# A change to a kernel

A Trainium2 kernel in raw Bass. Each change is traced through the code before it is run; then its result is given, and at the end why.

## The inputs

From the reference program:

~~~python
D_MODEL = 1024
BATCH = 1
SEQ = 256
DEPTH = 2
GRID_W = 64
CTX_LEN = 256
N_EVEN = (DEPTH + 1) // 2
N_ODD = DEPTH // 2
RMS_EPS = 1e-6
POOL_WIDTH = D_MODEL // 2
POOL_WINDOWS = (2, 4, 8, 16)
POOL_GROUP = POOL_WIDTH // len(POOL_WINDOWS)
HG_WIDTH = D_MODEL // 2
HG_HEAD_DIM = 128
HG_HEADS = HG_WIDTH // HG_HEAD_DIM
HG_CHUNK = 64
AB_IN = POOL_WIDTH + 5 * HG_WIDTH
AB_MIX = POOL_WIDTH + HG_WIDTH
ATT_HEAD_DIM = 128
ATT_HEADS = D_MODEL // ATT_HEAD_DIM
ATT_KV_HEADS = 2
ATT_GROUP = ATT_HEADS // ATT_KV_HEADS
ATT_IN = (ATT_HEADS + 2 * ATT_KV_HEADS) * ATT_HEAD_DIM
Q_BLOCK = 128
ROPE_THETA = 10000.0
FFN_HIDDEN = ((8 * D_MODEL + 3 * 256 - 1) // (3 * 256)) * 256
F32 = jnp.float32
CHUNK = 64
D_PLE = 256
N_EVEN_2 = (DEPTH + 1) // 2
N_ODD_2 = DEPTH // 2
D_FF = 2816
A_HEADS = 8
A_KV_HEADS = 2
A_GROUP = A_HEADS // A_KV_HEADS
A_HEAD_DIM = 64
A_WIDTH = A_HEADS * A_HEAD_DIM
A_KV_WIDTH = A_KV_HEADS * A_HEAD_DIM
A_WINDOW = 128
B_WIDTH = 512
B_BLOCKS = 8
def setup_inputs(seed=0):
    out = dict(first_inputs(seed))
    for name, value in second_inputs(seed + 1).items():
        if name != "x":
            out[name + "_2"] = value
    return out
def setup_inputs(seed=0):
    import zlib
    import numpy as np
    out = dict(_drawn_inputs(seed))
    spreads = {}
    factors = {'norm_g': 3.676,
     'hg_lower': 8.0,
     'hg_onorm_g': 8.0,
     'att_qnorm_g': 8.0,
     'att_knorm_g': 8.0,
     'ple_bg_2': 8.0,
     'a_sinks_2': 8.0,
     'b_conv_b_2': 4.898,
     'b_ba_2': 64.0,
     'b_bx_2': 45.448,
     'c_norm_g_2': 25.493}
    for name, (base, spread) in spreads.items():
        noise = np.random.default_rng([zlib.crc32(name.encode()), seed]).standard_normal(out[name].shape)
        drawn = base * np.exp(spread * noise) if base else spread * noise
        out[name] = jnp.asarray(drawn.astype(out[name].dtype))
    for name, factor in factors.items():
        out[name] = (out[name] * factor).astype(out[name].dtype)
    return out
~~~

## The kernel

This version passes the check below. Parts that the changes do not touch are left out, as marked.

~~~python
from contextlib import ExitStack
import numpy as np
import concourse.bass as bass
from concourse import mybir
F32 = mybir.dt.float32
U8 = mybir.dt.uint8
ALU = mybir.AluOpType
ACT = mybir.ActivationFunctionType
AX = mybir.AxisListType
P = 128
D = 1024
DT = D // P
T = 256
T2 = 2 * T
CTX, LAT, BOTH = slice(0, T), slice(T, T2), slice(0, T2)
CHUNK_COLS = 2048
SLOTS = 6
FF = 2816
FF_STEPS = FF // 256
FF_CHUNKS = 3 * FF_STEPS
RMS_EPS = 1e-6
LN_EPS = 1e-5
ALPHA2 = 2.0
ALPHA = ALPHA2 ** 0.5
HEADS = 4
LEVELS = 7
NCH = T2 // P
STAGES = [("ada0", 24), ("mix0_in", 12), ("mix0_out", 4), ("ffn0_lat", FF_CHUNKS), ("ffn0_ctx", FF_CHUNKS),
# ... lines 29 to 31 left out
START, _n = {}, 0
for _name, _count in STAGES:
    START[_name] = _n
    _n += _count
N_USES = _n
N_CHUNKS = N_USES - FF_CHUNKS
SMALL = {}
# ... lines 39 to 46 left out
SMALL_COLS = _at
G_MIX, SH_MIX, G_MIXOUT, G_FFN, SH_FFN, G_FFNOUT = range(6)
class Signals:
    def __init__(self, nc, stack, counts):
        self.nc, self.stack, self.counts = nc, stack, counts
        self.sems, self.raised, self.marks = {}, {}, {}
    def __getitem__(self, name):
        if name not in self.sems:
            self.sems[name] = self.stack.enter_context(self.nc.semaphore(name))
        return self.sems[name]
    def mark(self, name, key=None, by=1):
        self.raised[name] = self.raised.get(name, 0) + by
        self.marks[name, key] = self.raised[name]
        return by
    def at(self, name, key=None):
        return 1 if self.counts is None else self.counts[name, key]
class Order:
    def __init__(self, sem):
        self.sem, self.n = sem, 0
    def step(self):
        self.n += 1
        return 1
def bc(ap, shape):
    return ap.broadcast_to(shape)
def build(nc, stream, small, xt, consts, masks, extra, out, counts=None, stop=None, dbg=None):
    with ExitStack() as stack:
        sb = lambda name, shape, dt=F32: stack.enter_context(nc.sbuf_tensor(name, shape, dt))
        S = Signals(nc, stack, counts)
        ring = sb("ring", [P, SLOTS, CHUNK_COLS])
        X = sb("X", [P, DT, T2])
        H = sb("H", [P, DT, T2])
        SQ = sb("SQ", [P, DT, T2])
        RI = sb("RI", [P, T2])
        SM = sb("SM", [P, SMALL_COLS])
        CO = sb("CO", [P, 4 * P])
        M8 = sb("M8", [P, 2 * LEVELS * 256], U8)
        ARENA_COLS = 24832
        AR = sb("AR", [P, ARENA_COLS])
        CS = sb("CS", [P, DT, 2])
        MOD = sb("MOD", [P, 48, 2])
        GV = sb("GV", [P, 6, DT, 2])
        EPS = sb("EPS", [P, 3])
        TMP = sb("TMP", [P, 64])
        ZERO = sb("ZERO", [P, P])
        PS = stack.enter_context(nc.psum_tensor("PS", [P, 8, 512], F32))
        IDENT, ONES, ROPE, CAUSAL = (CO[:, i * P:(i + 1) * P] for i in range(4))
        sm = lambda name: SM[:, SMALL[name]]
        mod_of = lambda kind, k, s: GV[:, kind, k, s:s + 1]
        STREAM = {0: LAT, 1: CTX}
        arrived = [S[f"chunk_arrived_{i}"] for i in range(SLOTS)]
        multiplied = S["chunk_multiplied"]
        ffn_silu = S["ffn_silu"]
        ffn_gated = S["ffn_gated"]
        FFN_INDEX = {n: i for i, n in enumerate(k for k, _ in STAGES if k.startswith("ffn"))}
        def arena(at, *shape):
            n = int(np.prod(shape))
            assert at + n <= ARENA_COLS
            v = AR[:, at:at + n]
            if len(shape) == 1:
                return v
            names = "abcd"[:len(shape)]
            return v.rearrange(f"p ({' '.join(names)}) -> p {' '.join(names)}",
                               **{c: s for c, s in zip(names, shape)})
        MASKS = H.rearrange("p a b -> p (a b)")[:, 0:2 * LEVELS * 256]
        GATE = arena(22784, 2, 512)
        GATED = arena(23808, 2, 2, T)
        def need_chunk(eng, n):
            eng.wait_ge(arrived[n % SLOTS], 16 * (n // SLOTS + 1))
        def need_product(eng, n):
            eng.wait_ge(multiplied, n + 1)
        def pe_chunk_tokens_move(pe, n, x, cols, bank, width):
            need_chunk(pe, n)
            for j in range(2):
                o = PS[:, bank + j, 0:width] if width == T2 else PS[:, bank, j * T:(j + 1) * T]
                for k in range(DT):
                    ins = pe.matmul(o, ring[:, n % SLOTS, k * 256 + j * P:k * 256 + (j + 1) * P],
                                    x[:, k, cols], start=(k == 0), stop=(k == DT - 1))
            ins.then_inc(multiplied, 1)
        def pe_chunk_tokens_stay(pe, n, x, first, tiles, bank):
            need_chunk(pe, n)
            for t in range(tiles):
                for k in range(DT):
                    ins = pe.matmul(PS[:, bank + t // 2, (t % 2) * 256:(t % 2 + 1) * 256],
                                    x[:, k, first + t * P:first + (t + 1) * P],
                                    ring[:, n % SLOTS, k * 256:(k + 1) * 256],
                                    start=(k == 0), stop=(k == DT - 1))
            ins.then_inc(multiplied, 1)
        def pe_sum_features(pe, tag, src, width, bank=7):
            for k, a in enumerate(src):
                ins = pe.matmul(PS[:, bank, 0:width], ONES, a, start=(k == 0), stop=(k == len(src) - 1))
            ins.then_inc(S["feature_sums"], S.mark("feature_sums", tag))
        def pe_norm(pe, tag, cols):
            pe.wait_ge(S["squares"], S.at("squares", tag))
            pe_sum_features(pe, tag, [SQ[:, k, cols] for k in range(DT)], cols.stop - cols.start)
        def pe_ada(pe, layer):
            n0 = START[f"ada{layer}"]
            with pe.Fori(0, 24 // SLOTS) as r:
                for j in range(SLOTS):
                    pe.wait_ge(arrived[(n0 + j) % SLOTS], r * 16 + 16 * ((n0 + j) // SLOTS + 1))
                    for i in range(2):
                        for k in range(DT):
                            w = ring[:, (n0 + j) % SLOTS, k * 256 + i * P:k * 256 + (i + 1) * P]
                            ins = pe.matmul(PS[:, 6, bass.ds(r * (4 * SLOTS) + (4 * j + 2 * i), 2)], w, CS[:, k, :],
                                            start=(k == 0), stop=(k == DT - 1), skip_group_check=True)
                    ins.then_inc(multiplied, 1)
        def pe_ffn(pe, tag, x, cols):
            n0, c = START[tag], FFN_INDEX[tag]
            g0 = c * FF_STEPS
            def gate_up(d, na, more):
                for half, n in ((0, na), (1, na + 1)):
                    pe.wait_ge(arrived[n % SLOTS], more(16) + 16 * (n // SLOTS + 1))
                    for j in range(2):
                        for k in range(DT):
                            ins = pe.matmul(PS[:, 4 + 2 * d + half, j * T:(j + 1) * T],
                                            ring[:, n % SLOTS, k * 256 + j * P:k * 256 + (j + 1) * P],
                                            x[:, k, cols], start=(k == 0), stop=(k == DT - 1))
                    ins.then_inc(multiplied, 1)
            def down(d, n, last, more):
                pe.wait_ge(arrived[n % SLOTS], more(16) + 16 * (n // SLOTS + 1))
                for f in range(2):
                    for m in range(DT):
                        ins = pe.matmul(PS[:, m // 2, (m % 2) * T:(m % 2 + 1) * T],
                                        ring[:, n % SLOTS, f * D + m * P:f * D + (m + 1) * P],
                                        GATED[:, d, f, :], start=False, stop=(last and f == 1), skip_group_check=True)
                ins.then_inc(multiplied, 1)
            flat = lambda v: 0
            for b in range(4):
                pe.matmul(PS[:, b, 0:2], ZERO[:, :], ZERO[:, 0:2], start=True, stop=False, skip_group_check=True)
            gate_up(0, n0, flat)
            with pe.Fori(0, (FF_STEPS - 1) // 2) as r:
                for it in (1, 2):
                    more = lambda v: r * v
                    na = n0 + 3 * it - 1
                    gate_up(it % 2, na, more)
                    pe.wait_ge(ffn_gated, r * 2 + (g0 + it))
                    down((it - 1) % 2, na + 2, False, more)
            pe.wait_ge(ffn_gated, g0 + FF_STEPS)
            down((FF_STEPS - 1) % 2, n0 + FF_CHUNKS - 1, True, flat)
        def sp_load(sp, n, i, wait, slot):
            if wait is not None:
                sp.wait_ge(multiplied, wait)
            src = stream[bass.ds(i, 1), :, :].rearrange("o p n -> p (o n)")
            sp.dma_start(ring[:, slot, :], src).then_inc(arrived[slot], 16)
        def sp_stream(sp, first, count, shift):
            n = first
            while n < first + count and (n < SLOTS or (first + count - n) % SLOTS or n % SLOTS):
                sp_load(sp, n, n - shift, n + 1 - SLOTS if n >= SLOTS else None, n % SLOTS)
                n += 1
            rounds = (first + count - n) // SLOTS
            if rounds:
                with sp.Fori(0, rounds) as r:
                    for j in range(SLOTS):
                        sp_load(sp, n + j, r * SLOTS + (n + j - shift), r * SLOTS + (n + j + 1 - SLOTS), j)
        def act_rinv(act, order, tag, width, of, eps, bank=7):
            act.wait_ge(S["feature_sums"], S.at("feature_sums", tag))
            act.activation(RI[:, 0:width], PS[:, bank, 0:width], ACT.Ln, scale=1.0 / of, bias=EPS[:, eps:eps + 1]).then_inc(order.sem, order.step())
            act.wait_ge(order.sem, order.n)
            act.activation(RI[:, 0:width], RI[:, 0:width], ACT.Exp, scale=-0.5).then_inc(S["rinv"], S.mark("rinv", tag))
        def act_squares(act, tag, src, cols):
            act.activation(SQ[:, :, cols], src, ACT.Square).then_inc(S["squares"], S.mark("squares", tag))
        def act_ffn(act, tag):
            n0, g0 = START[tag], FFN_INDEX[tag] * FF_STEPS
            def step(d, na, more):
                act.wait_ge(multiplied, more(3) + na + 1)
                act.activation(GATE[:, d, :], PS[:, 4 + 2 * d, :], ACT.Silu).then_inc(ffn_silu, 1)
            step(0, n0, lambda v: 0)
            with act.Fori(0, (FF_STEPS - 1) // 2) as r:
                for it in (1, 2):
                    step(it % 2, n0 + 3 * it - 1, lambda v: r * (2 * v))
        def dve_ffn(dve, tag):
            n0, g0 = START[tag], FFN_INDEX[tag] * FF_STEPS
            def step(d, silu, nb, down, more):
                dve.wait_ge(ffn_silu, more(1) + silu)
                dve.wait_ge(multiplied, more(3) + nb + 1)
                if down is not None:
                    dve.wait_ge(multiplied, more(3) + down + 1)
                dve.tensor_tensor(GATED[:, d, :, :].rearrange("p a b -> p (a b)"), GATE[:, d, :],
                                  PS[:, 5 + 2 * d, :], ALU.mult).then_inc(ffn_gated, 1)
            flat = lambda v: 0
            step(0, g0 + 1, n0 + 1, None, flat)
            step(1, g0 + 2, n0 + 3, None, flat)
            with dve.Fori(0, (FF_STEPS - 3) // 2) as r:
                for it in (2, 3):
                    step(it % 2, g0 + it + 1, n0 + 3 * it, n0 + 3 * it - 2, lambda v: r * (2 * v))
            it = FF_STEPS - 1
            step(it % 2, g0 + it + 1, n0 + 3 * it, n0 + 3 * it - 2, flat)
        def rows(lo, hi):
            return bc(RI[:, lo:hi].unsqueeze(1), [P, DT, hi - lo])
        def dve_modulate(dve, order, tag, cols, g, sh, streams):
            dve.wait_ge(S["rinv"], S.at("rinv", tag))
            dve.tensor_tensor(SQ[:, :, cols], X[:, :, cols], rows(0, cols.stop - cols.start), ALU.mult).then_inc(order.sem, order.step())
            dve.wait_ge(order.sem, order.n)
            for s in streams:
                c = STREAM[s]
                for k in range(DT):
                    ins = dve.tensor_scalar(H[:, k, c], SQ[:, k, c], mod_of(g, k, s), mod_of(sh, k, s), ALU.mult, ALU.add)
                    if s != streams[-1] or k != DT - 1:
                        ins.then_inc(order.sem, order.step())
            ins.then_inc(S["normed"], S.mark("normed", tag))
        def dve_residual(dve, order, tag, y, g, s, ri=0):
            c = STREAM[s]
            dve.wait_ge(S["rinv"], S.at("rinv", tag))
            dve.tensor_tensor(SQ[:, :, c], y, rows(ri, ri + T), ALU.mult).then_inc(order.sem, order.step())
            dve.wait_ge(order.sem, order.n)
            for k in range(DT):
                ins = dve.scalar_tensor_tensor(out=X[:, k, c], in0=SQ[:, k, c], scalar=mod_of(g, k, s), in1=X[:, k, c],
                                               op0=ALU.mult, op1=ALU.add)
                if k < DT - 1:
                    ins.then_inc(order.sem, order.step())
            ins.then_inc(S["residual"], S.mark("residual", (tag, s)))
# ... lines 257 to 271 left out
        Q = arena(0, HEADS, T2)
        GS = arena(2048, HEADS, T2)
# ... lines 274 to 276 left out
        V = arena(12288, NCH, 512)
        A = arena(14336, HEADS, T2)
        U = arena(16384, HEADS, 2, T + 32)
        KT = arena(16384 + 2304, 2, 3, 512)
        ST = arena(16384 + 2304 + 3072, 2, 3, 512)
        INVC = arena(16384 + 2304, 4, T)
        SA = arena(16384 + 2304 + 1024, 2, T + 32)
        SB = arena(16384 + 2304 + 1024 + 576, 2, T + 32)
        E2 = SQ[:, :, :].rearrange("p (s a) n -> p s (a n)", s=2)
        W2 = H[:, :, :].rearrange("p (s a) n -> p s (a n)", s=2)
        STEPS = [(lv, d) for lv in range(LEVELS) for d in range(2)]
        ORD = [[0, 1, 2, 3], [1, 0, 3, 2]]
        def halves(ap, lv, which):
            return ap.rearrange("p (n two h) -> p n two h", two=2, h=1 << lv)[:, :, which, :]
# ... lines 291 to 372 left out
        def evac0(i):
            return ("taken_vector", i) if i in (8, 9, 10, 11) else ("taken_scalar", i)
# ... lines 375 to 564 left out
        AH, AKV = 8, 2
        QR = arena(0, AH, T)
        KR = arena(2048, AKV, T2)
        VV = arena(3072, NCH, AKV * P)
        RN = arena(4096, 6, T2)
        COS, SIN = arena(7168, T), arena(7424, T)
        RT = arena(7680, 2, T)
        PR = arena(8192, 2, T2)
        PT = arena(9216, 2, NCH, T)
        CAT1 = arena(11264, AH, T)
        NEGMAX, PSUM_OF, RECIP = (arena(13312 + 16 * i, 16) for i in range(3))
        UNITS = 2 * AH
        ROPE_BANKS = [6, 7, 0, 1, 2]
        QUERY_SCALE = float(P) ** -0.5
# ... lines 579 to 598 left out
            def scores(i):
                h, tt = i // 2, i % 2
                pe.wait_ge(S["rotated"], S.at("rotated", 0))
                pe.wait_ge(S["rotated"], S.at("rotated", 1 + h // 2))
                if i >= 2:
                    pe.wait_ge(S["probs"], S.at("probs", i - 2))
                pe.matmul(PS[:, 3 + i % 2, :], QR[:, h, tt * P:(tt + 1) * P], KR[:, h // 4, :], start=True, stop=True).then_inc(S["scores"], S.mark("scores", i))
            def values(i):
                h, tt = i // 2, i % 2
                pe.wait_ge(S["probs_scaled"], S.at("probs_scaled", i))
                if i >= 2:
                    pe.wait_ge(S["probs_turned"], S.at("probs_turned", i - 2))
                for st in range(NCH):
                    ins = pe.transpose(PS[:, 5 + i % 2, st * P:(st + 1) * P], PR[:, i % 2, st * P:(st + 1) * P], IDENT)
                ins.then_inc(S["turned"], S.mark("turned", i))
            def mix(h):
                pe.wait_ge(S["probs_turned"], S.at("probs_turned", 2 * h + 1))
                hp = h // 2
                if h % 2 == 0 and hp >= 2:
                    pe.wait_ge(S["heads_taken"], S.at("heads_taken", hp - 2))
                for st in range(NCH):
                    ins = pe.matmul(PS[:, (7, 0)[hp % 2], (h % 2) * T:(h % 2 + 1) * T], VV[:, st, (h // 4) * P:(h // 4 + 1) * P],
                                    PT[:, h % 2, st, :], start=(st == 0), stop=(st == NCH - 1))
                ins.then_inc(S["head_mixed"], S.mark("head_mixed", h))
# ... lines 623 to 649 left out
            def exps(i):
                act.wait_ge(S["neg_max"], S.at("neg_max", i))
                if i >= 2:
                    act.wait_ge(S["turned"], S.at("turned", i - 2))
                act.activation(PR[:, i % 2, :], PS[:, 3 + i % 2, :], ACT.Exp, bias=NEGMAX[:, i:i + 1],
                                      scale=QUERY_SCALE, accum_out=PSUM_OF[:, i:i + 1]).then_inc(S["probs"], S.mark("probs", i))
# ... lines 656 to 686 left out
            def maxima(i):
                dve.wait_ge(S["scores"], S.at("scores", i))
                dve.tensor_reduce(NEGMAX[:, i:i + 1], PS[:, 3 + i % 2, :], AX.X, ALU.max).then_inc(order.sem, order.step())
                dve.wait_ge(order.sem, order.n)
                dve.tensor_scalar(NEGMAX[:, i:i + 1], NEGMAX[:, i:i + 1], -QUERY_SCALE, None, ALU.mult).then_inc(S["neg_max"], S.mark("neg_max", i))
# ... lines 692 to 702 left out
        def take_heads(dve, hp):
            dve.wait_ge(S["head_mixed"], S.at("head_mixed", 2 * hp + 1))
            dve.tensor_copy(CAT1[:, 2 * hp:2 * hp + 2, :].rearrange("p a b -> p (a b)"), PS[:, (7, 0)[hp % 2], :]).then_inc(S["heads_taken"], S.mark("heads_taken", hp))
        ACC = PS[:, 0:4, :].rearrange("p b (m t) -> p (b m) t", t=T)
        XL = X[:, :, LAT]
        def pe_layernorm(pe, tag):
            pe.wait_ge(S["summed"], S.at("summed", tag))
            pe_sum_features(pe, (tag, "mean"), [X[:, k, LAT] for k in range(DT)], T)
            pe.wait_ge(S["centred"], S.at("centred", tag))
            pe_norm(pe, tag, LAT)
        def act_layernorm(act, order, tag):
            act.wait_ge(S["centred"], S.at("centred", tag))
            act_squares(act, tag, XL, LAT)
            act_rinv(act, order, tag, T, D, 1)
        def dve_layernorm(dve, order, tag, coef, g):
            dve.scalar_tensor_tensor(out=XL, in0=ACC, scalar=coef / ALPHA, in1=XL, op0=ALU.mult, op1=ALU.add).then_inc(S["summed"], S.mark("summed", tag))
            dve.wait_ge(S["feature_sums"], S.at("feature_sums", (tag, "mean")))
            mean = bc(PS[:, 7, 0:T].unsqueeze(1), [P, DT, T])
            dve.wait_ge(S["summed"], S.at("summed", tag))
            dve.scalar_tensor_tensor(out=XL, in0=mean, scalar=-1.0 / D, in1=XL, op0=ALU.mult, op1=ALU.add).then_inc(S["centred"], S.mark("centred", tag))
            dve.wait_ge(S["rinv"], S.at("rinv", tag))
            dve.tensor_tensor(SQ[:, :, LAT], XL, rows(0, T), ALU.mult).then_inc(order.sem, order.step())
            dve.wait_ge(order.sem, order.n)
            for k in range(DT):
                ins = dve.tensor_scalar(X[:, k, LAT], SQ[:, k, LAT], sm("ln_g")[:, g * 8 + k:g * 8 + k + 1],
                                        sm("ln_b")[:, g * 8 + k:g * 8 + k + 1], ALU.mult, ALU.add)
                if k < DT - 1:
                    ins.then_inc(order.sem, order.step())
            ins.then_inc(S["ln_out"], S.mark("ln_out", tag))
            dve.wait_ge(S["ln_out"], S.at("ln_out", tag))
        PEMB = arena(20736, 2, 2, T)
        def pe_ple(pe, l):
            n0 = START[f"ple{l}"]
            for i in range(4):
                pe_chunk_tokens_move(pe, n0 + i, X, LAT, i, T)
            need_chunk(pe, n0 + 4)
            pe.wait_ge(S["emb_loaded"], S.at("emb_loaded", l))
            for m in range(DT):
                for k in range(2):
                    ins = pe.matmul(PS[:, 4 + m // 2, (m % 2) * T:(m % 2 + 1) * T],
                                    ring[:, (n0 + 4) % SLOTS, k * D + m * P:k * D + (m + 1) * P], PEMB[:, l - 2, k, :],
                                    start=(k == 0), stop=(k == 1))
            ins.then_inc(multiplied, 1)
        def act_ple(act, order, l):
            for m in range(DT):
                need_product(act, START[f"ple{l}"] + m // 2)
                b = (l - 2) * 8 + m
                act.activation(SQ[:, m, LAT], ACC[:, m, :], ACT.Sigmoid, bias=sm("ple_bg")[:, b:b + 1]).then_inc(S["ple_gate"], S.mark("ple_gate", (l, m)))
        def dve_ple(dve, order, l):
            need_product(dve, START[f"ple{l}"] + 4)
            dve.wait_ge(S["ple_gate"], S.at("ple_gate", (l, DT - 1)))
            dve.tensor_tensor(SQ[:, :, LAT], SQ[:, :, LAT], PS[:, 4:8, :].rearrange("p b (m t) -> p (b m) t", t=T), ALU.mult).then_inc(order.sem, order.step())
            dve.wait_ge(order.sem, order.n)
            dve.tensor_tensor(XL, XL, SQ[:, :, LAT], ALU.add).then_inc(S["ple_out"], S.mark("ple_out", l))
            dve.wait_ge(S["ple_out"], S.at("ple_out", l))
        WH, KEYS = 8, 384
        KV = arena(0, 512)
        QW = arena(512, 4, T)
        BXR = arena(1536, 4, T)
        BX = arena(2560, 4, T)
        BG = arena(3584, 4, T)
        BIAS = arena(4608, WH, KEYS)
        SC = arena(7680, WH, KEYS)
        PTW = arena(10752, WH, KEYS)
        CAT2 = arena(13824, DT, T)
        GR, GI = arena(15872, 4, T), arena(16896, 4, T)
        LA, TH = arena(17920, 4, T), arena(18944, 4, T)
        WAX = H[:, 0:2, :].rearrange("p a (i n) -> p (a i) n", i=4)
        MW, NMW, ESW, SUMW, DENW = (arena(19968 + 16 * i, WH, 2) for i in range(5))
        SPL = arena(20048, 4, 4)
        flat = lambda ap: ap.rearrange("p a b -> p (a b)")
        def blocks(ap):
            return ap[:, :, 0:P], ap[:, :, P:KEYS]
        SCORE_BANKS = [7, 0, 1, 2]
# ... lines 777 to 946 left out
        QKV = arena(0, 24, T)
        QD, KD3, VD = QKV[:, 0:8, :], QKV[:, 8:16, :], QKV[:, 16:24, :]
        ZS = arena(6144, DH, T)
        RN3 = arena(8192, 8, T2)
        XI, XT = arena(8192, 4, T2), arena(10240, 4, T2)
        QG, KBG = arena(12288, DH, T), arena(14336, DH, T)
        DM = arena(16384, DH, T)
        LT = arena(18432, DH, T)
        AT = arena(20480, DH, T)
        ROWS = arena(22528, 2, T)
        GROW, BROW = ROWS[0:DH, 0, :], ROWS[0:DH, 1, :]
        W8 = arena(23040, 4, T)
        COLS = arena(24064, 2, 3, DH)
        NA = TMP[0:DH, 0:2]
        ZT, CT = SQ[:, 0:4, :], SQ[:, 4:8, :]
        VB, KDEC = (H[:, 4 * i:4 * i + 4, :].rearrange("p a (b n) -> p (a b) n", b=4) for i in range(2))
        OD = arena(0, DH, T)
        ST3 = arena(16384, DH * P)
        RV = arena(18432, 2, DH * P)
        NEGL = X[:, 0:4, CTX]
        def unit(i):
            return i // 4, slice((i % 4) * P, (i % 4 + 1) * P)
# ... lines 969 to 1223 left out
            def mask(lv, g):
                if lv:
                    dve.wait_ge(S["product"], S.at("product", (lv - 1, g)))
                m = bc(NEGL[:, lv // 2, (lv % 2) * P:(lv % 2 + 1) * P].unsqueeze(1), [P, 4, P])
                dve.tensor_tensor(by4(CT[:, g, :]), by4(lt4[:, g, :]), m, ALU.mult).then_inc(S["masked_l"], S.mark("masked_l", (lv, g)))
# ... lines 1229 to 1263 left out
        PARTS = ["mix0", "layer0", "mix1", "layer1", "preffn2", "mix2", "layer2", "preffn3", "mix3", "layer3"]
        AFTER = {"mix0": "mix0_out", "layer0": "ffn0_ctx", "mix1": "mix1_out", "layer1": "ffn1_lat", "preffn2": "ffn2",
                 "mix2": "mix2_out", "layer2": "ple2", "preffn3": "ffn4", "mix3": "mix3_out", "layer3": "ple3"}
        LASTUSE = START[AFTER[stop or "layer3"]] + dict(STAGES)[AFTER[stop or "layer3"]]
        go = lambda part: stop is None or PARTS.index(part) <= PARTS.index(stop)
        def dve_rest(dve, order):
# ... lines 1270 to 1274 left out
            dve_residual(dve, order, "mix1_post", ACC, G_MIXOUT, 0)
            dve.wait_ge(S["residual"], S.at("residual", ("mix1_post", 0)))
            if not go("layer1"):
                return
            dve_modulate(dve, order, "ffn1_pre", LAT, G_FFN, SH_FFN, (0,))
            dve_ffn(dve, "ffn1_lat")
            dve_residual(dve, order, "ffn1_lat", ACC, G_FFNOUT, 0)
            dve.wait_ge(S["residual"], S.at("residual", ("ffn1_lat", 0)))
            for l in (2, 3):
                if not go(f"preffn{l}"):
                    return
                dve_ffn(dve, f"ffn{2 * l - 2}")
# ... lines 1287 to 1295 left out
                dve_ffn(dve, f"ffn{2 * l - 1}")
# ... lines 1297 to 1317 left out
        def _(pe):
# ... lines 1319 to 1328 left out
            pe.wait_ge(S["normed"], S.at("normed", "ffn0_pre"))
            pe_ffn(pe, "ffn0_lat", H, LAT)
            pe_norm(pe, "ffn0_lat", LAT)
            pe.wait_ge(S["residual"], S.at("residual", ("ffn0_lat", 0)))
            pe_ffn(pe, "ffn0_ctx", H, CTX)
            pe_norm(pe, "ffn0_ctx", CTX)
            if not go("mix1"):
                return
            pe.wait_ge(S["residual"], S.at("residual", ("ffn0_ctx", 1)))
            pe_ada(pe, 1)
            pe_norm(pe, "mix1", BOTH)
# ... lines 1340 to 1344 left out
            pe.wait_ge(S["normed"], S.at("normed", "ffn1_pre"))
            pe_ffn(pe, "ffn1_lat", H, LAT)
# ... lines 1347 to 1349 left out
            pe.wait_ge(S["residual"], S.at("residual", ("ffn1_lat", 0)))
            pe_ffn(pe, "ffn2", X, LAT)
            pe_layernorm(pe, "ffn2")
            if not go("mix2"):
                return
            pe.wait_ge(S["ln_out"], S.at("ln_out", "ffn2"))
            pe_mix2(pe)
            pe_layernorm(pe, "mix2")
            if not go("layer2"):
                return
            pe.wait_ge(S["ln_out"], S.at("ln_out", "mix2"))
            pe_ffn(pe, "ffn3", X, LAT)
            pe_layernorm(pe, "ffn3")
            pe.wait_ge(S["ln_out"], S.at("ln_out", "ffn3"))
            pe_ple(pe, 2)
            if not go("preffn3"):
                return
            pe.wait_ge(S["ple_out"], S.at("ple_out", 2))
            pe_ffn(pe, "ffn4", X, LAT)
            pe_layernorm(pe, "ffn4")
            if not go("mix3"):
                return
            pe.wait_ge(S["ln_out"], S.at("ln_out", "ffn4"))
            pe_mix3(pe)
            pe_layernorm(pe, "mix3")
            if not go("layer3"):
                return
            pe.wait_ge(S["ln_out"], S.at("ln_out", "mix3"))
            pe_ffn(pe, "ffn5", X, LAT)
            pe_layernorm(pe, "ffn5")
            pe.wait_ge(S["ln_out"], S.at("ln_out", "ffn5"))
            pe_ple(pe, 3)
        @block.scalar
        def _(act):
            order = Order(S["scalar_order"])
            act.wait_ge(S["small_loaded"], S.at("small_loaded"))
            act.activation(CS[:, :, :], sm("cvec").rearrange("p (k s) -> p k s", s=2), ACT.Silu).then_inc(S["cond_silu"], S.mark("cond_silu"))
            act.wait_ge(S["lower_max"], S.at("lower_max"))
            act.activation(TMP[:, 32:48], TMP[:, 32:48], ACT.Exp).then_inc(S["lower_exp"], S.mark("lower_exp"))
# ... lines 1389 to 1395 left out
            if stop == "mix0":
                return
            act.wait_ge(S["residual"], S.at("residual", ("mix0_post", 1)))
            act_squares(act, "ffn0_pre", X[:, :, :], BOTH)
            act_rinv(act, order, "ffn0_pre", T2, D, 0)
            for s, tag in ((0, "ffn0_lat"), (1, "ffn0_ctx")):
                act_ffn(act, tag)
# ... lines 1403 to 1405 left out
            if not go("mix1"):
                return
            act.wait_ge(S["residual"], S.at("residual", ("ffn0_ctx", 1)))
            act_squares(act, "mix1", X[:, :, :], BOTH)
            act_rinv(act, order, "mix1", T2, D, 0)
# ... lines 1411 to 1414 left out
            if not go("layer1"):
                return
            act.wait_ge(S["residual"], S.at("residual", ("mix1_post", 0)))
            act_squares(act, "ffn1_pre", XL, LAT)
            act_rinv(act, order, "ffn1_pre", T, D, 0)
            act_ffn(act, "ffn1_lat")
# ... lines 1421 to 1423 left out
            for l in (2, 3):
                if not go(f"preffn{l}"):
                    return
                act_ffn(act, f"ffn{2 * l - 2}")
# ... lines 1428 to 1434 left out
                act_ffn(act, f"ffn{2 * l - 1}")
# ... lines 1436 to 1438 left out
        def _(dve):
# ... lines 1440 to 1444 left out
            lo = sm("lower").rearrange("p (r n) -> p r n", r=2)
            dve.tensor_tensor(TMP[:, 48:56], lo[:, 0, :], lo[:, 1, :], ALU.max).then_inc(order.sem, order.step())
            dve.wait_ge(order.sem, order.n)
            dve.tensor_tensor(TMP[:, 32:40], lo[:, 0, :], TMP[:, 48:56], ALU.subtract).then_inc(order.sem, order.step())
            dve.tensor_tensor(TMP[:, 40:48], lo[:, 1, :], TMP[:, 48:56], ALU.subtract).then_inc(S["lower_max"], S.mark("lower_max"))
            dve.wait_ge(S["lower_exp"], S.at("lower_exp"))
# ... lines 1451 to 1465 left out
            if stop == "mix0":
                dve.wait_ge(S["residual"], S.at("residual", ("mix0_post", 1)))
                dve.memset(TMP[:, 62:63], 0.0).then_inc(S["finished"], S.mark("finished"))
                return
            dve_modulate(dve, order, "ffn0_pre", BOTH, G_FFN, SH_FFN, (0, 1))
            for s, tag in ((0, "ffn0_lat"), (1, "ffn0_ctx")):
                dve_ffn(dve, tag)
                dve_residual(dve, order, tag, ACC, G_FFNOUT, s)
            dve.wait_ge(S["residual"], S.at("residual", ("ffn0_ctx", 1)))
            dve_rest(dve, order)
            dve.memset(TMP[:, 62:63], 0.0).then_inc(S["finished"], S.mark("finished"))
        @block.gpsimd
        def _(pool):
            order = Order(S["pool_order"])
            pool_mix0(pool, order)
            if not go("mix1"):
                return
            pool.wait_ge(S["residual"], S.at("residual", ("mix0_post", 1)))
            pool.dma_start(AR[:, 7168:7680], extra["rope"]).then_inc(S["rope_loaded"], S.mark("rope_loaded", by=16))
            pemb = PEMB.rearrange("p l k t -> p (l k t)")
            pool.dma_start(pemb, extra["pt"]).then_inc(S["emb_loaded"], S.mark("emb_loaded", 2, by=16))
# ... lines 1487 to 1499 left out
def tiles(a):
    a = np.asarray(a)
    a = a.reshape(*a.shape[:-1], a.shape[-1] // P, P)
    return np.ascontiguousarray(np.moveaxis(a, -1, 0))
def chunks_in(w):
    k, n = w.shape
    return w.reshape(k // P, P, n // 256, 256).transpose(2, 1, 0, 3).reshape(n // 256, P, -1)
def chunks_out(w):
    return w.reshape(w.shape[0] // 256, 2, P, D).transpose(0, 2, 1, 3).reshape(-1, P, 2 * D)
def chunks_ffn(wg, wu, wd):
    g, u, d = chunks_in(wg), chunks_in(wu), chunks_out(wd)
    order = [g[0], u[0]]
    for i in range(1, FF_STEPS):
        order += [g[i], u[i], d[i - 1]]
    return np.stack(order + [d[FF_STEPS - 1]])
def shape_constants():
# ... lines 1516 to 1527 left out
    for lv in range(LEVELS):
        h = 1 << lv
        for d in range(2):
# ... lines 1531 to 1533 left out
            masks[:, 2 * lv + d] = np.tile((same & in_k).astype(np.float32), (1, NCH))
# ... lines 1535 to 1540 left out
    ang = np.concatenate([np.tile(pos[a][None, :] * freq[:, None], (2, 1)) for a in range(2)], 0)
    ropes = np.concatenate([np.cos(ang), np.sin(ang)], 1).astype(np.float32)
    bias = np.zeros((P, 8, 384), np.float32)
    for half, (at, keys) in enumerate(((0, P), (P, T))):
# ... lines 1545 to 1615 left out
def program(nc, arrays, out_shape, counts=None, stop=None):
    aps = {n: nc.dram_tensor(n, a.shape, mybir.dt.from_np(a.dtype), kind="ExternalInput").ap() for n, a in arrays.items()}
    out = nc.dram_tensor("out", out_shape, F32, kind="ExternalOutput").ap()
    extra = {n: aps[n] for n in aps if n not in ("stream", "small", "xt", "consts", "masks")}
    marks = build(nc, aps["stream"], aps["small"], aps["xt"], aps["consts"], aps["masks"], extra, out, counts, stop)
    return marks
def kernel(**inputs):
    import concourse.bacc as _bacc
    from concourse.bass_utils import run_bass_kernel_spmd as _run
    arrays = lay_out(inputs)
    shape = (P, DT, T)
    counts = program(_bacc.Bacc("TRN2", target_bir_lowering=False, num_devices=1), arrays, shape)
    nc = _bacc.Bacc("TRN2", target_bir_lowering=False, num_devices=1)
    program(nc, arrays, shape, counts)
    r = _run(nc, [arrays], core_ids=[0])
    y = r.results[0]["out"]
    return np.ascontiguousarray(y.transpose(2, 1, 0)).reshape(1, T, D)
~~~

## The check

Each version is built for the chip and then run in the instruction-level simulator with its race detector on. The run must end, and the outputs must be finite and agree with the reference within bounds. A version can fail by a data race, a semaphore race, a deadlock, NaN or inf, wrong values, a read of memory that it has not written, or a refusal by the build. The simulator fills memory that was never written with NaN and refuses most reads of bytes that still belong to an earlier tile.

## Change 1, to the kernel above

~~~diff
--- before.py
+++ after.py
@@ -3,6 +3,7 @@
 import concourse.bass as bass
 from concourse import mybir
 F32 = mybir.dt.float32
+F32R = mybir.dt.float32r
 U8 = mybir.dt.uint8
 ALU = mybir.AluOpType
 ACT = mybir.ActivationFunctionType
@@ -72,7 +73,14 @@
     with ExitStack() as stack:
         sb = lambda name, shape, dt=F32: stack.enter_context(nc.sbuf_tensor(name, shape, dt))
         S = Signals(nc, stack, counts)
+        ARENA_COLS = 24832
+        def same_place(name, shape):
+            with nc.sbuf_tensor(name, shape, F32R) as rounded:
+                return rounded
+        RING_R = same_place("ring_r", [P, SLOTS, CHUNK_COLS])
         ring = sb("ring", [P, SLOTS, CHUNK_COLS])
+        AR_R = same_place("AR_r", [P, ARENA_COLS])
+        AR = sb("AR", [P, ARENA_COLS])
         X = sb("X", [P, DT, T2])
         H = sb("H", [P, DT, T2])
         SQ = sb("SQ", [P, DT, T2])
@@ -80,8 +88,6 @@
         SM = sb("SM", [P, SMALL_COLS])
         CO = sb("CO", [P, 4 * P])
         M8 = sb("M8", [P, 2 * LEVELS * 256], U8)
-        ARENA_COLS = 24832
-        AR = sb("AR", [P, ARENA_COLS])
         CS = sb("CS", [P, DT, 2])
         MOD = sb("MOD", [P, 48, 2])
         GV = sb("GV", [P, 6, DT, 2])
@@ -96,12 +102,15 @@
         arrived = [S[f"chunk_arrived_{i}"] for i in range(SLOTS)]
         multiplied = S["chunk_multiplied"]
         ffn_silu = S["ffn_silu"]
+        ffn_hidden = S["ffn_hidden"]
         ffn_gated = S["ffn_gated"]
+        split_hi = S["split_hi"]
+        split_lo = S["split_lo"]
         FFN_INDEX = {n: i for i, n in enumerate(k for k, _ in STAGES if k.startswith("ffn"))}
-        def arena(at, *shape):
+        def arena(at, *shape, of=AR):
             n = int(np.prod(shape))
             assert at + n <= ARENA_COLS
-            v = AR[:, at:at + n]
+            v = of[:, at:at + n]
             if len(shape) == 1:
                 return v
             names = "abcd"[:len(shape)]
@@ -109,7 +118,10 @@
                                **{c: s for c, s in zip(names, shape)})
         MASKS = H.rearrange("p a b -> p (a b)")[:, 0:2 * LEVELS * 256]
         GATE = arena(22784, 2, 512)
-        GATED = arena(23808, 2, 2, T)
+        HIDDEN = arena(23808, 2, 2 * T)
+        W_HI = arena(8192, 3, CHUNK_COLS, of=AR_R)
+        X_HI, X_LO = (arena(14336 + 2048 * i, DT, T, of=AR_R) for i in range(2))
+        G_HI, G_LO = (arena(18432 + 1024 * i, 2, 2, T, of=AR_R) for i in range(2))
         def need_chunk(eng, n):
             eng.wait_ge(arrived[n % SLOTS], 16 * (n // SLOTS + 1))
         def need_product(eng, n):
@@ -149,39 +161,49 @@
                             ins = pe.matmul(PS[:, 6, bass.ds(r * (4 * SLOTS) + (4 * j + 2 * i), 2)], w, CS[:, k, :],
                                             start=(k == 0), stop=(k == DT - 1), skip_group_check=True)
                     ins.then_inc(multiplied, 1)
-        def pe_ffn(pe, tag, x, cols):
+        def pe_ffn(pe, tag):
             n0, c = START[tag], FFN_INDEX[tag]
-            g0 = c * FF_STEPS
-            def gate_up(d, na, more):
-                for half, n in ((0, na), (1, na + 1)):
-                    pe.wait_ge(arrived[n % SLOTS], more(16) + 16 * (n // SLOTS + 1))
+            g0, s0 = c * FF_STEPS, c * FF_CHUNKS
+            def need_split(r, i):
+                pe.wait_ge(split_lo, r + (s0 + i + 1))
+            def gate_up(d, i, r):
+                for half in range(2):
+                    n = n0 + i + half
+                    need_split(r, i + half)
                     for j in range(2):
+                        o = PS[:, 4 + 2 * d + half, j * T:(j + 1) * T]
                         for k in range(DT):
-                            ins = pe.matmul(PS[:, 4 + 2 * d + half, j * T:(j + 1) * T],
-                                            ring[:, n % SLOTS, k * 256 + j * P:k * 256 + (j + 1) * P],
-                                            x[:, k, cols], start=(k == 0), stop=(k == DT - 1))
+                            if i + half + j == 0 and k == 4:
+                                pe.wait_ge(S["x_lo"], S.at("x_lo", (tag, 1)))
+                            w = slice(k * 256 + j * P, k * 256 + (j + 1) * P)
+                            w_hi, w_lo = W_HI[:, (i + half) % 3, w], RING_R[:, n % SLOTS, w]
+                            pe.matmul(o, w_hi, X_HI[:, k, :], start=(k == 0), stop=False)
+                            pe.matmul(o, w_hi, X_LO[:, k, :], start=False, stop=False)
+                            ins = pe.matmul(o, w_lo, X_HI[:, k, :], start=False, stop=(k == DT - 1))
                     ins.then_inc(multiplied, 1)
-            def down(d, n, last, more):
-                pe.wait_ge(arrived[n % SLOTS], more(16) + 16 * (n // SLOTS + 1))
+            def down(d, i, last, r):
+                n = n0 + i
+                need_split(r, i)
                 for f in range(2):
                     for m in range(DT):
-                        ins = pe.matmul(PS[:, m // 2, (m % 2) * T:(m % 2 + 1) * T],
-                                        ring[:, n % SLOTS, f * D + m * P:f * D + (m + 1) * P],
-                                        GATED[:, d, f, :], start=False, stop=(last and f == 1), skip_group_check=True)
+                        o = PS[:, m // 2, (m % 2) * T:(m % 2 + 1) * T]
+                        w = slice(f * D + m * P, f * D + (m + 1) * P)
+                        w_hi, w_lo = W_HI[:, i % 3, w], RING_R[:, n % SLOTS, w]
+                        pe.matmul(o, w_hi, G_HI[:, d, f, :], start=False, stop=False, skip_group_check=True)
+                        pe.matmul(o, w_hi, G_LO[:, d, f, :], start=False, stop=False, skip_group_check=True)
+                        ins = pe.matmul(o, w_lo, G_HI[:, d, f, :], start=False, stop=(last and f == 1), skip_group_check=True)
                 ins.then_inc(multiplied, 1)
-            flat = lambda v: 0
+            pe.wait_ge(S["x_lo"], S.at("x_lo", (tag, 0)))
             for b in range(4):
                 pe.matmul(PS[:, b, 0:2], ZERO[:, :], ZERO[:, 0:2], start=True, stop=False, skip_group_check=True)
-            gate_up(0, n0, flat)
+            gate_up(0, 0, 0)
             with pe.Fori(0, (FF_STEPS - 1) // 2) as r:
                 for it in (1, 2):
-                    more = lambda v: r * v
-                    na = n0 + 3 * it - 1
-                    gate_up(it % 2, na, more)
+                    gate_up(it % 2, 3 * it - 1, r * 6)
                     pe.wait_ge(ffn_gated, r * 2 + (g0 + it))
-                    down((it - 1) % 2, na + 2, False, more)
+                    down((it - 1) % 2, 3 * it + 1, False, r * 6)
             pe.wait_ge(ffn_gated, g0 + FF_STEPS)
-            down((FF_STEPS - 1) % 2, n0 + FF_CHUNKS - 1, True, flat)
+            down((FF_STEPS - 1) % 2, FF_CHUNKS - 1, True, 0)
         def sp_load(sp, n, i, wait, slot):
             if wait is not None:
                 sp.wait_ge(multiplied, wait)
@@ -204,32 +226,74 @@
             act.activation(RI[:, 0:width], RI[:, 0:width], ACT.Exp, scale=-0.5).then_inc(S["rinv"], S.mark("rinv", tag))
         def act_squares(act, tag, src, cols):
             act.activation(SQ[:, :, cols], src, ACT.Square).then_inc(S["squares"], S.mark("squares", tag))
+        def act_split_chunk(act, tag, i, r=0, turns=0):
+            n = START[tag] + i
+            act.wait_ge(arrived[n % SLOTS], turns * 16 + 16 * (n // SLOTS + 1))
+            act.wait_ge(multiplied, r + (START[tag] + max(i - 2, 0)))
+            act.activation(W_HI[:, i % 3, :], ring[:, n % SLOTS, :], ACT.Identity).then_inc(split_hi, 1)
+        def dve_split_chunk(dve, tag, i, r=0):
+            n = START[tag] + i
+            dve.wait_ge(split_hi, r + (FFN_INDEX[tag] * FF_CHUNKS + i + 1))
+            dve.tensor_tensor(RING_R[:, n % SLOTS, :], ring[:, n % SLOTS, :], W_HI[:, i % 3, :], ALU.subtract).then_inc(split_lo, 1)
+        def act_split_first(act, tag):
+            for i in range(3):
+                act_split_chunk(act, tag, i)
+        def dve_split_first(dve, tag):
+            for i in range(3):
+                dve_split_chunk(dve, tag, i)
+        def act_split_input(act, tag, x):
+            act.wait_ge(multiplied, START[tag])
+            for h in range(2):
+                act.activation(X_HI[:, 4 * h:4 * h + 4, :], x[:, 4 * h:4 * h + 4, :], ACT.Identity).then_inc(S["x_hi"], S.mark("x_hi", (tag, h)))
+        def dve_split_input(dve, tag, x):
+            for h in range(2):
+                dve.wait_ge(S["x_hi"], S.at("x_hi", (tag, h)))
+                dve.tensor_tensor(X_LO[:, 4 * h:4 * h + 4, :], x[:, 4 * h:4 * h + 4, :], X_HI[:, 4 * h:4 * h + 4, :],
+                                  ALU.subtract).then_inc(S["x_lo"], S.mark("x_lo", (tag, h)))
         def act_ffn(act, tag):
-            n0, g0 = START[tag], FFN_INDEX[tag] * FF_STEPS
-            def step(d, na, more):
-                act.wait_ge(multiplied, more(3) + na + 1)
-                act.activation(GATE[:, d, :], PS[:, 4 + 2 * d, :], ACT.Silu).then_inc(ffn_silu, 1)
-            step(0, n0, lambda v: 0)
-            with act.Fori(0, (FF_STEPS - 1) // 2) as r:
+            n0 = START[tag]
+            def silu(it, r=0):
+                act.wait_ge(multiplied, r + (n0 + max(3 * it - 1, 0) + 1))
+                act.activation(GATE[:, it % 2, :], PS[:, 4 + 2 * (it % 2), :], ACT.Silu).then_inc(ffn_silu, 1)
+            def splits(it, r=0, turns=0):
+                for i in range(3 * it + (2 if it else 3), min(3 * it + 5, FF_CHUNKS)):
+                    act_split_chunk(act, tag, i, r, turns)
+            silu(0)
+            splits(0)
+            with act.Fori(0, (FF_STEPS - 3) // 2) as r:
                 for it in (1, 2):
-                    step(it % 2, n0 + 3 * it - 1, lambda v: r * (2 * v))
+                    silu(it, r * 6)
+                    splits(it, r * 6, r)
+            for it in (FF_STEPS - 2, FF_STEPS - 1):
+                silu(it)
+                splits(it)
         def dve_ffn(dve, tag):
             n0, g0 = START[tag], FFN_INDEX[tag] * FF_STEPS
-            def step(d, silu, nb, down, more):
-                dve.wait_ge(ffn_silu, more(1) + silu)
-                dve.wait_ge(multiplied, more(3) + nb + 1)
-                if down is not None:
-                    dve.wait_ge(multiplied, more(3) + down + 1)
-                dve.tensor_tensor(GATED[:, d, :, :].rearrange("p a b -> p (a b)"), GATE[:, d, :],
-                                  PS[:, 5 + 2 * d, :], ALU.mult).then_inc(ffn_gated, 1)
-            flat = lambda v: 0
-            step(0, g0 + 1, n0 + 1, None, flat)
-            step(1, g0 + 2, n0 + 3, None, flat)
+            def gating(it, steps=0, r=0):
+                d = it % 2
+                dve.wait_ge(ffn_silu, steps + (g0 + it + 1))
+                dve.wait_ge(multiplied, r + (n0 + (3 * it if it else 1) + 1))
+                if it >= 2:
+                    dve.wait_ge(multiplied, r + (n0 + 3 * it - 1))
+                gate, up = GATE[:, d, :], PS[:, 5 + 2 * d, :]
+                both = lambda ap: ap[:, d, :, :].rearrange("p a b -> p (a b)")
+                dve.tensor_tensor(both(G_HI), gate, up, ALU.mult).then_inc(ffn_hidden, 1)
+                dve.tensor_tensor(HIDDEN[:, d, :], gate, up, ALU.mult).then_inc(ffn_hidden, 1)
+                dve.wait_ge(ffn_hidden, steps * 2 + 2 * (g0 + it + 1))
+                dve.tensor_tensor(both(G_LO), HIDDEN[:, d, :], both(G_HI), ALU.subtract).then_inc(ffn_gated, 1)
+            gating(0)
+            for i in (3, 4):
+                dve_split_chunk(dve, tag, i)
+            def step(it, steps=0, r=0):
+                dve_split_chunk(dve, tag, 3 * it + 2, r)
+                gating(it, steps, r)
+                for i in range(3 * it + 3, min(3 * it + 5, FF_CHUNKS)):
+                    dve_split_chunk(dve, tag, i, r)
+            step(1)
             with dve.Fori(0, (FF_STEPS - 3) // 2) as r:
                 for it in (2, 3):
-                    step(it % 2, g0 + it + 1, n0 + 3 * it, n0 + 3 * it - 2, lambda v: r * (2 * v))
-            it = FF_STEPS - 1
-            step(it % 2, g0 + it + 1, n0 + 3 * it, n0 + 3 * it - 2, flat)
+                    step(it, r * 2, r * 6)
+            step(FF_STEPS - 1)
         def rows(lo, hi):
             return bc(RI[:, lo:hi].unsqueeze(1), [P, DT, hi - lo])
         def dve_modulate(dve, order, tag, cols, g, sh, streams):
@@ -1277,12 +1341,16 @@
             if not go("layer1"):
                 return
             dve_modulate(dve, order, "ffn1_pre", LAT, G_FFN, SH_FFN, (0,))
+            dve_split_first(dve, "ffn1_lat")
+            dve_split_input(dve, "ffn1_lat", H[:, :, LAT])
             dve_ffn(dve, "ffn1_lat")
             dve_residual(dve, order, "ffn1_lat", ACC, G_FFNOUT, 0)
             dve.wait_ge(S["residual"], S.at("residual", ("ffn1_lat", 0)))
             for l in (2, 3):
                 if not go(f"preffn{l}"):
                     return
+                dve_split_first(dve, f"ffn{2 * l - 2}")
+                dve_split_input(dve, f"ffn{2 * l - 2}", XL)
                 dve_ffn(dve, f"ffn{2 * l - 2}")
                 need_product(dve, START[f"ffn{2 * l - 2}"] + FF_CHUNKS - 1)
                 dve_layernorm(dve, order, f"ffn{2 * l - 2}", 0.5, 3 * (l - 2))
@@ -1293,6 +1361,8 @@
                 dve_layernorm(dve, order, f"mix{l}", 1.0, 3 * (l - 2) + 1)
                 if not go(f"layer{l}"):
                     return
+                dve_split_first(dve, f"ffn{2 * l - 1}")
+                dve_split_input(dve, f"ffn{2 * l - 1}", XL)
                 dve_ffn(dve, f"ffn{2 * l - 1}")
                 need_product(dve, START[f"ffn{2 * l - 1}"] + FF_CHUNKS - 1)
                 dve_layernorm(dve, order, f"ffn{2 * l - 1}", 0.5, 3 * (l - 2) + 2)
@@ -1326,11 +1396,10 @@
             if stop == "mix0":
                 return
             pe_norm(pe, "ffn0_pre", BOTH)
-            pe.wait_ge(S["normed"], S.at("normed", "ffn0_pre"))
-            pe_ffn(pe, "ffn0_lat", H, LAT)
+            pe_ffn(pe, "ffn0_lat")
             pe_norm(pe, "ffn0_lat", LAT)
             pe.wait_ge(S["residual"], S.at("residual", ("ffn0_lat", 0)))
-            pe_ffn(pe, "ffn0_ctx", H, CTX)
+            pe_ffn(pe, "ffn0_ctx")
             pe_norm(pe, "ffn0_ctx", CTX)
             if not go("mix1"):
                 return
@@ -1342,13 +1411,11 @@
             if not go("layer1"):
                 return
             pe_norm(pe, "ffn1_pre", LAT)
-            pe.wait_ge(S["normed"], S.at("normed", "ffn1_pre"))
-            pe_ffn(pe, "ffn1_lat", H, LAT)
+            pe_ffn(pe, "ffn1_lat")
             pe_norm(pe, "ffn1_lat", LAT)
             if not go("preffn2"):
                 return
-            pe.wait_ge(S["residual"], S.at("residual", ("ffn1_lat", 0)))
-            pe_ffn(pe, "ffn2", X, LAT)
+            pe_ffn(pe, "ffn2")
             pe_layernorm(pe, "ffn2")
             if not go("mix2"):
                 return
@@ -1357,15 +1424,13 @@
             pe_layernorm(pe, "mix2")
             if not go("layer2"):
                 return
-            pe.wait_ge(S["ln_out"], S.at("ln_out", "mix2"))
-            pe_ffn(pe, "ffn3", X, LAT)
+            pe_ffn(pe, "ffn3")
             pe_layernorm(pe, "ffn3")
             pe.wait_ge(S["ln_out"], S.at("ln_out", "ffn3"))
             pe_ple(pe, 2)
             if not go("preffn3"):
                 return
-            pe.wait_ge(S["ple_out"], S.at("ple_out", 2))
-            pe_ffn(pe, "ffn4", X, LAT)
+            pe_ffn(pe, "ffn4")
             pe_layernorm(pe, "ffn4")
             if not go("mix3"):
                 return
@@ -1374,8 +1439,7 @@
             pe_layernorm(pe, "mix3")
             if not go("layer3"):
                 return
-            pe.wait_ge(S["ln_out"], S.at("ln_out", "mix3"))
-            pe_ffn(pe, "ffn5", X, LAT)
+            pe_ffn(pe, "ffn5")
             pe_layernorm(pe, "ffn5")
             pe.wait_ge(S["ln_out"], S.at("ln_out", "ffn5"))
             pe_ple(pe, 3)
@@ -1399,6 +1463,9 @@
             act_squares(act, "ffn0_pre", X[:, :, :], BOTH)
             act_rinv(act, order, "ffn0_pre", T2, D, 0)
             for s, tag in ((0, "ffn0_lat"), (1, "ffn0_ctx")):
+                act_split_first(act, tag)
+                act.wait_ge(S["normed"], S.at("normed", "ffn0_pre"))
+                act_split_input(act, tag, H[:, :, STREAM[s]])
                 act_ffn(act, tag)
                 need_product(act, START[tag] + FF_CHUNKS - 1)
                 act_squares(act, tag, ACC, STREAM[s])
@@ -1417,6 +1484,9 @@
             act.wait_ge(S["residual"], S.at("residual", ("mix1_post", 0)))
             act_squares(act, "ffn1_pre", XL, LAT)
             act_rinv(act, order, "ffn1_pre", T, D, 0)
+            act_split_first(act, "ffn1_lat")
+            act.wait_ge(S["normed"], S.at("normed", "ffn1_pre"))
+            act_split_input(act, "ffn1_lat", H[:, :, LAT])
             act_ffn(act, "ffn1_lat")
             need_product(act, START["ffn1_lat"] + FF_CHUNKS - 1)
             act_squares(act, "ffn1_lat", ACC, LAT)
@@ -1424,6 +1494,12 @@
             for l in (2, 3):
                 if not go(f"preffn{l}"):
                     return
+                act_split_first(act, f"ffn{2 * l - 2}")
+                if l == 2:
+                    act.wait_ge(S["residual"], S.at("residual", ("ffn1_lat", 0)))
+                else:
+                    act.wait_ge(S["ple_out"], S.at("ple_out", 2))
+                act_split_input(act, f"ffn{2 * l - 2}", XL)
                 act_ffn(act, f"ffn{2 * l - 2}")
                 act_layernorm(act, order, f"ffn{2 * l - 2}")
                 if not go(f"mix{l}"):
@@ -1432,6 +1508,9 @@
                 act_layernorm(act, order, f"mix{l}")
                 if not go(f"layer{l}"):
                     return
+                act_split_first(act, f"ffn{2 * l - 1}")
+                act.wait_ge(S["ln_out"], S.at("ln_out", f"mix{l}"))
+                act_split_input(act, f"ffn{2 * l - 1}", XL)
                 act_ffn(act, f"ffn{2 * l - 1}")
                 act_layernorm(act, order, f"ffn{2 * l - 1}")
                 act_ple(act, order, l)
@@ -1469,6 +1548,8 @@
                 return
             dve_modulate(dve, order, "ffn0_pre", BOTH, G_FFN, SH_FFN, (0, 1))
             for s, tag in ((0, "ffn0_lat"), (1, "ffn0_ctx")):
+                dve_split_first(dve, tag)
+                dve_split_input(dve, tag, H[:, :, STREAM[s]])
                 dve_ffn(dve, tag)
                 dve_residual(dve, order, tag, ACC, G_FFNOUT, s)
             dve.wait_ge(S["residual"], S.at("residual", ("ffn0_ctx", 1)))
~~~

### Trace

1. The hunks, in order.
- `F32R` is added. `same_place` opens an SBUF tensor, leaves its context and returns the handle. `ring` and `AR` are then allocated with the same shapes, and `AR` moves up.
- New semaphores are `ffn_hidden`, `split_hi`, `split_lo`, `x_hi` and `x_lo`. `arena` takes `of`.
- New areas: `HIDDEN` 23808–24832, `W_HI` 8192–14336, `X_HI` 14336–16384, `X_LO` 16384–18432, `G_HI` 18432–19456, `G_LO` 19456–20480.
- `pe_ffn` makes three F32R matmuls per product, waiting on `split_lo` and `x_lo`; banks 0–3 and 4–7 as before.
- New helpers split chunks and input. `act_ffn` and `dve_ffn` are rewritten.
- Call sites add the splits. PE loses its waits on `normed`, `residual`, `ln_out` and `ple_out` before some FFNs; ACT gains them.

2. Space and aliases. `ring` is 6·2048·4 = 49152 bytes and `AR` is 24832·4 = 99328 bytes per partition, as before. Each alias has the size of the tensor allocated right after its release, with nothing allocated between. Do the two coincide? The context-managed allocation deallocates on exit, so equal 4-byte shapes take the freed place. The alias adds no permanent space.

3. Operand types. `W_HI`, `X_HI` come from `act.activation(..., ACT.Identity)` with F32R output. `RING_R`, `X_LO`, `G_HI`, `G_LO` come from DVE `tensor_tensor` with F32R output. Each FFN matmul has two F32R operands; no DMA-written fp32 byte is read by one without a rounding write first. DVE inputs are SBUF, except `up = PS[:, 5 + 2 * d, :]`, a single PSUM input. All tensors start at partition 0. The 256-column output is half a bank. The Trainium skill does not give a rounding rule for this dtype, and no visible operand lacks a rounding write.

4. Chunk counts on ACT. `act_split_first` does i = 0,1,2. `splits(0)` covers range(3,5): 3,4. The loop has (11−3)//2 = 4 trips: trip 0 has 5,6,7 and 8,9,10; trip 3 adds 18 and gives 23..28. After it, `it=9` gives 29,30,31 and `it=10` gives range(32,33): 32. That totals 33 = `FF_CHUNKS`. One trip is six chunks, hence one turn of every ring slot, matching `turns * 16`. Both `i % 3` and `n % SLOTS` are unchanged by adding 6.

5. Chunk counts on DVE. First 0,1,2, then 3,4 after `gating(0)`. `step(1)` gives 5, then 6,7. Four trips of (2,3) cover it 2..9, chunks 8..31. `step(10)` gives 32 and an empty range. Total 33. PE uses 0,1; it=1 uses 2,3,4; it=2 uses 5,6,7; it=10 uses 29,30,31; then 32. Its wait for chunk i is `r + (s0 + i + 1)` on `split_lo`, exact with s0 = 33c. This assumes FFN stages run in the listed order, which existing `g0` also needs.

6. Can ACT overwrite `W_HI` while PE or DVE reads it? Chunk i reuses the place of i−3. `act.wait_ge(multiplied, r + (START[tag] + max(i - 2, 0)))` at i=5 asks n0+3, which means chunk 2 is multiplied. PE's matmul had waited for `split_lo`, so DVE's read is finished too. At trip 3, i=10: 18+n0+8 = n0+26, so effective chunk 28 waits for chunk 25. Closed by that wait.

7. Ring slots. ACT reads `ring`, DVE rewrites it in place after `split_hi`, PE reads `RING_R` after `split_lo`, and SP reloads after `multiplied` reaches n+1−6. This chain joins every access of the slot. The DVE subtraction reads and writes identical addresses in one instruction. The next DMA increment on `arrived[slot]` also follows `multiplied`, so the ACT wait cannot be satisfied by a later load in place of its own.

8. Gating. For it=0 DVE waits for silu g0+1 and multiplied n0+2, chunk 1. For it=5 (loop trip 1, it=3) it waits silu 2+g0+4 = g0+6 and multiplied 6+n0+10 = n0+16, chunk 15, the up chunk of step 5. `ffn_hidden` gets two per step: its wait is 4+2(g0+4) = 2(g0+6), exact. The G_LO subtraction therefore sees both writes finished, as needed on the Vector engine, where the Trainium skill's vector engine page says that the DRAIN alone does not make a same-engine read-after-write safe. `ffn_gated` rises only on the third instruction, so PE sees both parts.

9. Buffer reuse in `GATE`, `G_HI`, `G_LO`, `HIDDEN`. Step it overwrites parity it−2. Multiplied through up chunk 3it covers down(it−2), chunk 3it−2. PE began gate_up(it) after its wait for `ffn_gated` of it−2, which also frees banks 4+2d and 5+2d and lets silu overwrite `GATE`. At it=2: PE waits `ffn_gated` ≥ g0+1 before down(0), then gate_up(2) writes banks 4 and 5. Ordered.

10. Is there a cycle? Gate_up(it) needs split 3it−1, done by DVE ahead of gating(it−1), and split 3it, done after it. Gating(it−1) needs only silu(it−1) and chunk 3it−3, already available. ACT's chunk 3it+4 needs multiplied n0+3it+2, meaning down(it−1), whose chunk 3it+1 ACT split in the previous step. DVE's leading split 3it+2 needs ACT past silu(it) and multiplied n0+3it, reached at gate chunk 3it−1. At it=1: PE runs 0,1; ACT splits 3,4; DVE gates and splits 3,4; PE runs 2,3,4; ACT splits 5,6,7. At the end DVE splits 32, gates 10, PE finishes. SP needs only chunk i−6 done. No cycle appears.

11. Input split. PE waits for `x_lo` (tag,0), then at i+half+j=0 and k=4 for (tag,1). Blocks k=0..3 lie in the first half; all later matmuls follow the second wait. ACT's `act.wait_ge(multiplied, START[tag])` protects `X_HI`, and DVE inherits it through `x_hi`. ACT and DVE both do chunk splits before input splits, so their orders agree.

12. Removed PE waits. ffn0_lat and ffn1_lat: ACT waits `normed`, then x_hi → x_lo → PE. ffn2: ACT waits residual; ffn3, ffn5: `ln_out`; ffn4: `ple_out`. Each reaches PE before the ZERO matmul on banks 0–3 and bank 7's next write. The context FFN retains PE's residual wait and reads H after ACT's `normed` wait. Later DVE writes of X follow ACT's reads through `x_hi`.

13. Does the wider arena use destroy live data? Rope constants sit at 7168–7680, below `W_HI`; `PEMB` is 20736–21760, above `G_LO`. CAT1 and CAT2 are read by output products, over before multiplied reaches START. The small mix2 vectors at 19968–20064 overlap `G_LO`; whether any is prepared before ffn2 lies in omitted lines. The remaining pool DMAs are omitted too. No printed access makes this a fault.

14. The same question for mix-stage writers still running when `W_HI` is first written: for ffn0 and ffn1 ACT has passed `act_rinv` after the mixer residual; for ffn3 and ffn5 it has passed the layernorm, and every product is complete. The printed dependencies are ordered.

15. Arithmetic is hi·hi + hi·lo + lo·hi; only lo·lo is dropped, plus rounding of the low part. ZERO matmuls clear each of banks 0–3 once, then all down products accumulate. The first gate product starts with `start=(k == 0)` only on its first of three.

16. No fault was found. The riskiest new access is ACT's rewrite of `W_HI`, closed by the `multiplied` wait in `act_split_chunk`; remaining doubt is the F32R alias and unseen arena lifetimes. The forecast is a pass.

Verdict before the run: it passes the check (chance of passing: 77 in 100).

### Result

The version passed the check.

## Why change 1 passed

A near version failed with a data race:

~~~text
PsumBankConflict: PSUM bank conflict (core 0): DVE READ(PS) and the earlier PE WRITE(PS) both use PSUM bank 0, partitions 0-31, and nothing orders them: the earlier instruction is PE instruction #6528 and engine DVE is only synchronized with PE instructions through #6527.
Prior Instruction I-3771 :  PE Matmult out=[dt.float32@PS_set:[[4096, 128], [1, 2]]] in=[dt.float32@ZERO_set:[[128, 128], [1, 2]], dt.float32@ZERO_set:[[128, 128], [1, 128]]] start_tensor_calc=True stop_tensor_calc=False tile_size=(128, 128) tile_position=(0, 0) 
[cut]
~~~

From that version to this one:

~~~diff
--- before.py
+++ after.py
@@ -174,6 +174,6 @@
                         o = PS[:, 4 + 2 * d + half, j * T:(j + 1) * T]
                         for k in range(DT):
-                            if i + half + j == 0 and k % 4 == 0:
-                                pe.wait_ge(S["x_lo"], S.at("x_lo", (tag, k // 4)))
+                            if i + half + j == 0 and k == 4:
+                                pe.wait_ge(S["x_lo"], S.at("x_lo", (tag, 1)))
                             w = slice(k * 256 + j * P, k * 256 + (j + 1) * P)
                             w_hi, w_lo = W_HI[:, (i + half) % 3, w], RING_R[:, n % SLOTS, w]
@@ -194,4 +194,5 @@
                         ins = pe.matmul(o, w_lo, G_HI[:, d, f, :], start=False, stop=(last and f == 1), skip_group_check=True)
                 ins.then_inc(multiplied, 1)
+            pe.wait_ge(S["x_lo"], S.at("x_lo", (tag, 0)))
             for b in range(4):
                 pe.matmul(PS[:, b, 0:2], ZERO[:, :], ZERO[:, 0:2], start=True, stop=False, skip_group_check=True)
~~~

The change removes PE's direct `pe.wait_ge(S["residual"], S.at("residual", ("ffn1_lat", 0)))` before `ffn2`. In the earlier passing kernel, that wait kept PE's ZERO matmuls off banks 0–3 until `dve_residual` had read `ACC`.

The replacement is `pe.wait_ge(S["x_lo"], S.at("x_lo", (tag, 0)))`, placed before those matmuls. ACT waits for the residual before raising `x_hi`, DVE waits for `x_hi` before raising `x_lo`, and PE waits for `x_lo`.

The near version made its first `x_lo` wait inside `gate_up`, at `k % 4 == 0`, after the ZERO matmuls. Its message names a DVE read and PE #6528, a two-column ZERO write in bank 0, with DVE synchronized only through #6527. The likely pair is `ffn2`'s first ZERO matmul and the `ffn1_lat` residual read. DVE reaches that read through `rinv`, which follows the `feature_sums` matmuls standing just before the ZERO matmul. The message does not name the FFN.

The deciding rule is in the message: two engines' accesses to one bank and the same partitions must be ordered. The Trainium skill's PSUM page states the hazard for the chip by bank and quadrant. Neither version has a chip run here: not run.

The trace in hindsight. The forecast was right. Step 12 decided it: it followed each removed PE wait through `x_hi` and `x_lo` and placed the result "before the ZERO matmul on banks 0–3". Step 16 instead named the `W_HI` rewrite as the riskiest access, while the near version's run points to the ZERO matmul. Step 3 overstates one point: "Each FFN matmul has two F32R operands" is false for the four ZERO matmuls in `pe_ffn`, whose operands are `dt.float32` in the near version's message. Nothing in the forecast turned on it. Step 2 rested on a guess about the allocator; the pass is consistent with the F32R aliases coinciding. Steps 13 and 14 leaned on omitted mixer lines, and the pass shows no conflict there that the simulator detected. It settles nothing about the chip.

To carry over. When a direct wait before an accumulator is replaced by a chain through input preparation, check that the chain's last wait stands before the first instruction that touches the bank, including a zeroing matmul that reads none of the prepared input.
